# A change to a kernel

A Trainium2 kernel in raw Bass for eight cores. Each change is traced through the code before it is run; then its result is given, and at the end why.

## The inputs

From the reference program:

~~~python
D_MODEL = 1024
BATCH = 1
SEQ = 1024
DEPTH = 2
N_MIXERS = 3
ROPE_THETA = 500000.0
EPS = 1e-6
BLOCK = 128
A_HEADS = 16
A_KV_HEADS = 4
A_HEAD_DIM = D_MODEL // A_HEADS
A_ROT_DIM = A_HEAD_DIM // 4
A_WINDOW = 128
B_CONV_WIDTH = 3
C_HEADS = 16
C_NOPE_DIM = 64
C_ROPE_DIM = 32
C_V_DIM = 64
C_Q_RANK = 384
C_KV_RANK = 256
D_FF = ((8 * D_MODEL + 767) // 768) * 256
N_LAYERS_A = (DEPTH + N_MIXERS - 1) // N_MIXERS
N_LAYERS_B = (DEPTH + N_MIXERS - 2) // N_MIXERS
N_LAYERS_C = DEPTH // N_MIXERS
kernel_name = 'hybrid_swa_sink_shortconv_mla_swiglu'
_drawn_inputs = setup_inputs
def setup_inputs(seed: int = 0) -> dict:
    key = jax.random.key(seed)
    ks = jax.random.split(key, 24)
    d = D_MODEL
    out_scale = (2 * DEPTH) ** -0.5
    qkv_width = (A_HEADS + 2 * A_KV_HEADS) * A_HEAD_DIM
    dqk = C_NOPE_DIM + C_ROPE_DIM
    return {
        'x': _normal(ks[0], (BATCH, SEQ, d), 1.0),
        'positions': jax.random.randint(ks[1], (BATCH, 1), 0, 4096, dtype=jnp.int32) + jnp.arange(SEQ, dtype=jnp.int32)[None, :],
        'mix_norm': 1.0 + _normal(ks[2], (DEPTH, d), 0.02),
        'ffn_norm': 1.0 + _normal(ks[3], (DEPTH, d), 0.02),
        'a_w_qkv': _normal(ks[4], (N_LAYERS_A, d, qkv_width), d ** -0.5),
        'a_q_norm': 1.0 + _normal(ks[5], (N_LAYERS_A, A_HEAD_DIM), 0.02),
        'a_k_norm': 1.0 + _normal(ks[6], (N_LAYERS_A, A_HEAD_DIM), 0.02),
        'a_sinks': _normal(ks[7], (N_LAYERS_A, A_HEADS), 0.5),
        'a_w_o': _normal(ks[8], (N_LAYERS_A, A_HEADS * A_HEAD_DIM, d), (A_HEADS * A_HEAD_DIM) ** -0.5 * out_scale),
        'b_w_in': _normal(ks[9], (N_LAYERS_B, d, 3 * d), d ** -0.5),
        'b_conv_w': _normal(ks[10], (N_LAYERS_B, B_CONV_WIDTH, d), B_CONV_WIDTH ** -0.5),
        'b_w_out': _normal(ks[11], (N_LAYERS_B, d, d), d ** -0.5 * out_scale),
        'c_w_down': _normal(ks[12], (N_LAYERS_C, d, C_Q_RANK + C_KV_RANK + C_ROPE_DIM), d ** -0.5),
        'c_q_a_norm': 1.0 + _normal(ks[13], (N_LAYERS_C, C_Q_RANK), 0.02),
        'c_kv_a_norm': 1.0 + _normal(ks[14], (N_LAYERS_C, C_KV_RANK), 0.02),
        'c_w_q_up': _normal(ks[15], (N_LAYERS_C, C_Q_RANK, C_HEADS * dqk), C_Q_RANK ** -0.5),
        'c_w_kv_up': _normal(ks[16], (N_LAYERS_C, C_KV_RANK, C_HEADS * (C_NOPE_DIM + C_V_DIM)), C_KV_RANK ** -0.5),
        'c_q_norm': 1.0 + _normal(ks[17], (N_LAYERS_C, dqk), 0.02),
        'c_k_norm': 1.0 + _normal(ks[18], (N_LAYERS_C, dqk), 0.02),
        'c_w_o': _normal(ks[19], (N_LAYERS_C, C_HEADS * C_V_DIM, d), (C_HEADS * C_V_DIM) ** -0.5 * out_scale),
        'f_w_gate_up': _normal(ks[20], (DEPTH, d, 2 * D_FF), d ** -0.5),
        'f_w_down': _normal(ks[21], (DEPTH, D_FF, d), D_FF ** -0.5 * out_scale),
    }
def setup_inputs(seed=0):
    import zlib
    import numpy as np
    out = dict(_drawn_inputs(seed))
    spreads = {}
    factors = {'mix_norm': 3.528, 'ffn_norm': 4.784, 'a_q_norm': 8.0, 'a_k_norm': 8.0, 'a_sinks': 29.915}
    for name, (base, spread) in spreads.items():
        noise = np.random.default_rng([zlib.crc32(name.encode()), seed]).standard_normal(out[name].shape)
        drawn = base * np.exp(spread * noise) if base else spread * noise
        out[name] = jnp.asarray(drawn.astype(out[name].dtype))
    for name, factor in factors.items():
        out[name] = (out[name] * factor).astype(out[name].dtype)
    return out
~~~

## The kernel

This version passes the check below. Parts that the changes do not touch are left out, as marked.

~~~python
import concourse.bass as bass
import numpy as np
from concourse import mybir
F32 = mybir.dt.float32
F32R = mybir.dt.float32r
I32 = mybir.dt.int32
ALU = mybir.AluOpType
ACT = mybir.ActivationFunctionType
N_CORES = 8
P = 128
D = 1024
S = 1024
KT = D // P
OWN = S // N_CORES
CW = 3
HALO = CW - 1
EPS = 1e-6
FF = ((8 * D + 767) // 768) * 256
FF_TILES = FF // P
# ... lines 20 to 25 left out
FULL = OWN + HALO
CTX = FULL + WINDOW
T_CTX, T_FULL, T_OWN = slice(0, CTX), slice(CTX - FULL, CTX), slice(CTX - OWN, CTX)
QB = FULL // 2
# ... lines 30 to 33 left out
PIECE = 2048
# ... lines 35 to 40 left out
DN0 = GU0 + FF_TILES
CU = DN0 + FF_TILES // 2
BB = CU + KT
OUT = BB + KT // 2
GU1 = OUT + KT // 2
DN1 = GU1 + FF_TILES
N_PIECES = DN1 + FF_TILES // 2
PER_PIECE = PIECE // P
SLOTS = 13
RING = 4
AHEAD = RING
E_CU, E_BB = FF_TILES, FF_TILES + KT
MUL_FFN1, MUL_CONV = FF_TILES + KT // 2, FF_TILES
FF_PAIRS = FF_TILES // 2
# ... lines 55 to 59 left out
G_COLS = G_INV + 1
C_ID, C_PERM, C_ONE, C_HALF, C_MASK = 0, P, 2 * P, 2 * P + 1, 2 * P + 4
C_COLS = C_MASK + 2 * KB
HALF_X, HALF_W = PER_HALF * CTX, PER_HALF * 2 * P
# ... lines 64 to 69 left out
PASSES = ((0, 0), (0, 1), (1, 0))
class Sums:
    def __init__(self, first, kt, stage, before, banks):
        self.first, self.kt, self.stage, self.before, self.banks = first, kt, stage, before, banks
        self.pieces = KT * kt // PER_PIECE
    def at_piece_end(self, m):
        return self.kt * (m + 1) % PER_PIECE == 0
    def ended(self, m):
        if self.at_piece_end(m):
            return True, self.first + self.kt * (m + 1) // PER_PIECE
        return False, self.before + sum(not self.at_piece_end(i) for i in range(m + 1))
# ... lines 81 to 87 stand in the diff
        e = 2.0 ** (np.floor(np.log2(abs(x))) - bits + 1)
        out.append(np.round(x / e) * e)
        x -= out[-1]
    return out
TWO_PI = parts_of(2 * np.pi, 8, 4)
def head_of(i, t, half):
    return (2 * (i // 2) + half) * GRP + (i % 2) * 2 + t
def decoder_kernel(nc, ctx, t, out):
    base = (nc.sbuf_base + 127) // 128 * 128
    at = [0]
    def sb(name, shape, dt, over=None):
        size = int(np.prod(shape)) * 4
        offset = at[0] if over is None else over
        if over is None:
            at[0] += (size + 31) // 32 * 32
        return nc.alloc_sbuf_tensor_at(name, [P] + shape, dt, offset=int(base + offset))
    RAW = [sb(f"RAW{s}", [PIECE], F32) for s in range(SLOTS)]
    W_LO = [sb(f"W_LO{s}", [PIECE], F32R, over=4 * PIECE * s) for s in range(SLOTS)]
    W_HI = sb("W_HI", [RING, PIECE], F32R)
    first_at = []
    FIRST, XH, WK = [], [], []
    for h in range(2):
        first_at.append(at[0])
        FIRST.append(sb(f"FIRST{h}", [FIRST_COLS[h]], F32))
        WK.append(FIRST[h][:, 0:HALF_W].rearrange("p (k n) -> p k n", n=2 * P))
        XH.append(FIRST[h][:, HALF_W:HALF_W + HALF_X].rearrange("p (k n) -> p k n", n=CTX))
    GT = FIRST[0][:, HALF_W + HALF_X:HALF_W + HALF_X + G_COLS]
    xsq_at = at[0]
    XSQ = sb("XSQ", [KT, CTX], F32)
    PT = sb("PT", [3, 2, 4 * QB], F32, over=xsq_at)
    PAIR_ROW = (2 * CTX * 4 + 31) // 32 * 32
    h_at = at[0]
    H = sb("H", [KT, CTX], F32)
    HR = sb("HR", [2, KT, OWN], F32R, over=h_at)
    o_at = at[0]
    OH = sb("OH", [4, 2, FULL], F32)
    at[0] = o_at + 7424
    ROW = (CTX * 4 + 31) // 32 * 32
    ANG = sb("ANG", [2, CTX], F32, over=o_at)
    POSF, TURNS = sb("POSF", [CTX], F32, over=o_at + 3 * ROW), sb("TURNS", [CTX], F32, over=o_at + 4 * ROW)
    COS, SIN, RSB = sb("COS", [CTX], F32), sb("SIN", [CTX], F32), sb("RSB", [CTX], F32)
    TABLES = sb("TABLES", [C_AT + C_COLS], F32)
    CONST, POSI = TABLES[:, C_AT:C_AT + C_COLS], TABLES[:, 0:CTX].bitcast(I32)
    NEGS = sb("NEGS", [4 * N_UNITS], F32)
    FETCH = sb("FETCH", [1], F32)
    MH, NS = sb("MH", [12], F32), sb("NS", [2, 12], F32)
    NQ, NEGG = sb("NQ", [2], F32), sb("NEGG", [1], F32)
    KNS, QNS = sb("KNS", [2, 12], F32), sb("QNS", [4, 2, 8], F32)
    STAT = sb("STAT", [3, 5, 4], F32)
    attention = at[0]
    K2 = sb("K2", [2, CTX], F32, over=xsq_at + PAIR_ROW)
    KSQ = sb("KSQ", [2, CTX], F32, over=o_at + 5 * ROW)
    KG, K1, KR, VT = (sb(n, [2, CTX], F32) for n in "KG K1 KR VT".split())
    VTOK = sb("VTOK", [4, HKV * HD], F32, over=first_at[0])
    QSQ, Q1 = sb("QSQ", [2, 2, FULL], F32, over=first_at[1]), sb("Q1", [2, FULL], F32, over=first_at[1] + 4 * 4 * FULL)
    QG, Q2 = sb("QG", [2, 2, FULL], F32), sb("Q2", [2, FULL], F32)
    QR = sb("QR", [4, 2, FULL], F32)
    PR = sb("PR", [3, 4, KB], F32)
    at[0] = attention
    a_at = at[0]
    AR = sb("AR", [FF_TILES, 2, OWN], F32R)
    A = sb("A", [FF_TILES, FULL], F32, over=a_at)
# ... lines 150 to 155 stand in the diff
    IDN, PERM = CONST[:, C_ID:C_ID + P], CONST[:, C_PERM:C_PERM + P]
    ONE, HALVES = CONST[:, C_ONE:C_ONE + 1], CONST[:, C_HALF:C_HALF + 2]
    def sem(name):
        return ctx.enter_context(nc.semaphore(name))
    first_in, k_used, zeros_set = [sem(f"first_in{h}") for h in range(2)], sem("k_used"), sem("zeros_set")
    stg = [sem(f"stg{s}") for s in range(SLOTS)]
    s_tables, s_out = sem("s_tables"), sem("s_out")
    w_hi, w_split, w_used = sem("w_hi"), sem("w_split"), sem("w_used")
    mh_set, ang, trig, negs = sem("mh_set"), sem("ang"), sem("trig"), sem("negs")
    n_sq, n_acc, n_ss, n_mean, n_pow, n_bc, n_rs, n_hi, n_lo = (sem("n_" + s) for s in "sq acc ss mean pow bc rs hi lo".split())
    k_g, k_sq, k_ss, k_mean, k_pow, k_bc, k_rot, k_1, k_2, k_t, k_r = (
        sem("k_" + s) for s in "g sq ss mean pow bc rot 1 2 t r".split())
    q_g, q_sq, q_ss, q_mean, q_pow, q_rot, q_1, q_2, q_r = (sem("q_" + s) for s in "g sq ss mean pow rot 1 2 r".split())
    v_ev, v_tr, v_tok = sem("v_ev"), sem("v_tr"), sem("v_tok")
    a_sc, a_ttr, a_nm, a_exp, a_den, a_inv, a_pn, a_pt, a_ptc, a_pv = (
        sem("a_" + s) for s in "sc ttr nm exp den inv pn pt ptc pv".split())
    o_out, o_sum, x_add = sem("o_out"), sem("o_sum"), sem("x_add")
    e_rs = sem("e_rs")
# ... lines 174 to 185 stand in the diff
    NORM_BANK = 4
    T_BANKS, Y_BANK = (4, 5), 6
    HALF_D = (slice(0, D // 2), slice(D // 2, D))
    KBLK = CTX // 3
    def x_of(k):
        return XH[k // PER_HALF][:, k % PER_HALF]
    def width(s):
        return s.stop - s.start
    def q_off(tile, qt):
        return tile * FULL + qt * QB
    def sync_program(sp):
        for h in range(2):
            sp.dma_start(FIRST[h][:], t[f"first{h}"]).then_inc(first_in[h], 16)
        sp.dma_start(TABLES[:], t["tables"]).then_inc(s_tables, 16)
        for p in range(N_PIECES):
            if p >= SLOTS:
                sp.wait_ge(w_used, p - SLOTS + 1)
            sp.dma_start(RAW[p % SLOTS][:], t["weights"][p]).then_inc(stg[p % SLOTS], 16)
        for h in range(2):
            sp.wait_ge(out_ready, h + 1)
            sp.dma_start(out[:, HALF_D[h]], XT[:, HALF_D[h]]).then_inc(s_out, 16)
        sp.wait_ge(s_out, 32)
    def tensor_program(pe):
        mm = nc.tensor.matmul
        def norm_stats(n):
            tok, nb = NORM_TOKENS[n], NORM_BLOCKS[n]
            w, bank = width(tok) // nb, NORM_BANK if n else START_NORM
            pe.wait_ge(n_acc, SQ_STEPS + (KT - 1) * n)
            for b in range(nb):
                c0 = tok.start + b * w
                i = mm(PS[0:w, bank, 400 + b:401 + b], XSQ[:, 0, c0:c0 + w], ONE, start=True, stop=True)
            if n == 0:
                for qt in range(2):
                    c0 = T_FULL.start + qt * QB
                    i = mm(PS[0:QB, bank, 404 + qt:405 + qt], XSQ[:, 0, c0:c0 + QB], ONE, start=True, stop=True)
            i.then_inc(n_ss, 1)
        def norm_spread(n):
            tok, nb = NORM_TOKENS[n], NORM_BLOCKS[n]
            w, bank = width(tok) // nb, NORM_BANK if n else START_NORM
            pe.wait_ge(n_pow, n + 1)
            for b in range(nb):
                i = mm(PS[:, bank, b * w:(b + 1) * w], NS[0:w, 1, b:b + 1].broadcast_to([w, P]), IDN[0:w, 0:w],
                       start=True, stop=True)
            i.then_inc(n_bc, 1)
        def product(p, bank, col, tok, fresh=None, at=0):
            n = width(tok)
            for k in range(KT):
                if fresh is not None:
                    pe.wait_ge(n_hi, KT * fresh + k + 1)
                c = k * 256 + col
                i = mm(PS[:, bank, at:at + n], RAW[p % SLOTS][:, c:c + P], H[:, k, tok], start=(k == 0), stop=(k == KT - 1))
            return i
        def down_part(sums, m, first, end, operand, n, ready):
            for k in range(first, end):
                q = m * sums.kt + k
                p, c = sums.first + q // PER_PIECE, q % PER_PIECE * P
                if q % PER_PIECE == 0:
                    loaded(p)
                if m == 0 or first or end < sums.kt:
                    pe.wait_ge(*ready(k))
                i = mm(PS[:, sums.banks[m % 3], 0:n], RAW[p % SLOTS][:, c:c + P], operand(k),
                       start=(k == 0), stop=(k == sums.kt - 1))
                if q % PER_PIECE == PER_PIECE - 1:
                    i.then_inc(w_used, 1)
                elif k == sums.kt - 1:
                    i.then_inc(d_done, 1)
        def down(sums, operand, n, ready, first=0):
            for m in range(first, KT):
                if m >= 3:
                    pe.wait_ge(x_add, KT * sums.stage + m - 2)
                down_part(sums, m, 0, sums.kt, operand, n, ready)
# ... lines 257 to 263 stand in the diff
                if k % PER_HALF == 0:
                    pe.wait_ge(first_in[k // PER_HALF], 16)
                for tile in range(2):
                    i = mm(PS[:, tile, 0:CTX], WK[k // PER_HALF][:, k % PER_HALF, tile * P:(tile + 1) * P], H[:, k, T_CTX],
                           start=(k == 0), stop=(k == KT - 1))
            i.then_inc(k_used, 1)
        def keys_rotated():
            pe.wait_ge(s_tables, 16)
            pe.wait_ge(k_g, 1)
            for tile in range(2):
                i = mm(PS[:, PT_BANKS[tile], 0:CTX], PERM, KG[:, tile, :], start=True, stop=True)
            i.then_inc(k_rot, 1)
        def keys_stats():
            pe.wait_ge(k_sq, 1)
            for b in range(3):
                for tile in range(2):
                    c = 4 * b + 2 * tile
                    i = mm(PS[0:KBLK, K_STATS, c:c + 2], KSQ[:, tile, b * KBLK:(b + 1) * KBLK], HALVES, start=True, stop=True)
            i.then_inc(k_ss, 1)
        def keys_spread():
            pe.wait_ge(k_2, 1)
            pe.wait_ge(k_pow, 1)
            for tile in range(2):
                for b in range(3):
                    for half in range(2):
                        c = 4 * b + 2 * tile + half
                        f = KNS[0:KBLK, 1, c:c + 1].broadcast_to([KBLK, HD])
                        i = mm(PS[HD * half:HD * half + HD, PT_BANKS[tile], b * KBLK:(b + 1) * KBLK], f, IDN[0:KBLK, 0:KBLK],
                               start=True, stop=True)
            i.then_inc(k_bc, 1)
        def queries(i, tile):
# ... lines 295 to 301 left out
            m = product(TQ[i], Q_BANKS[i], tile * P, T_FULL, at=tile * FULL)
            if tile:
                m.then_inc(w_used, 1)
# ... lines 305 to 314 left out
        def context_values(tile):
# ... lines 316 to 318 left out
            else:
                pe.wait_ge(n_rs, 1)
# ... lines 321 to 323 left out
            if tile:
                i.then_inc(w_used, 1)
# ... lines 326 to 373 left out
        def attended(i, first, end):
# ... lines 375 to 377 left out
            for m in range(first, end):
# ... lines 379 to 382 left out
                for t in range(2):
                    c, at = t * D + m * P, m % 3 * FULL
                    j = mm(PS[:, OUT_BANKS[b], at:at + FULL], RAW[(TO + i) % SLOTS][:, c:c + P], OH[:, i, t, :],
                           start=(i == 0 and t == 0 and m % 3 == 0), stop=(i == 3 and t == 1 and m in (2, 5, KT - 1)))
                if m == KT - 1:
                    j.then_inc(w_used, 1)
# ... lines 389 to 451 left out
        def gated(p, e, cols, tok, norm=None, between=None):
            loaded(p)
            if e >= E_BB + 3:
                pe.wait_ge(mul_done, MUL_CONV + e - E_BB - 2)
            elif e >= 3:
                pe.wait_ge(e_rs, e - 2)
            product(p, SETS[e % 3], cols[0], tok, norm)
# ... lines 459 to 479 stand in the diff
                pe.wait_ge(n_mean, 4)
            if q >= 2:
                pe.wait_ge(act_lo, q - 1)
# ... lines 483 to 512 stand in the diff
            last = n == FF_TILES // 2 - 1
            for f, h in [(0, 0), (1, 0), (0, 1), (1, 1)]:
                k = 2 * n + f
                pe.wait_ge(act_lo, n + 1)
                for w, a in PASSES:
                    c = f * D + h * (D // 2)
                    i = mm(PS[:, Y_BANK + h, :], AR[:, k, a, :], weight(p, w)[:, c:c + D // 2],
                           start=(k == 0 and (w, a) == PASSES[0]), stop=(k == FF_TILES - 1 and (w, a) == PASSES[-1]))
                if last and (f, h) == (1, 0):
                    i.then_inc(y_half, 1)
            i.then_inc(w_used, 1)
            if n == 0:
                inner_transposed(FF_PAIRS - 1)
    def scalar_program(act):
        def op(dst, src, f=ACT.Copy, **kw):
            return nc.scalar.activation(dst, src, f, **kw)
        def split_hi(p):
# ... lines 530 to 541 stand in the diff
        def down(sums):
            for i in range(sums.pieces):
                for m in sums.tiles_of(i):
                    act.wait_ge(x_add, KT * sums.stage + m + 1)
                    operand_hi(sums.stage + 1, m)
        act.wait_ge(mh_set, 1)
        op(FETCH[:], MH[:, 0:1])
        for h in range(2):
            act.wait_ge(first_in[h], 16)
            for k in range(PER_HALF * h, PER_HALF * (h + 1)):
                operand_hi(0, k)
        def queries_taken(i):
            act.wait_ge(w_used, TQ[i] + 1)
# ... lines 555 to 561 left out
            op(QG[:, i % 2, :, :], q, scale=NEGG[:]).then_inc(q_g, 1)
            op(QSQ[:, i % 2, :, :], q, ACT.Square).then_inc(q_sq, 1)
        act.wait_ge(k_used, 1)
        op(KG[:], PS[:, 0:2, 0:CTX], scale=GT[:, G_K:G_K + 1]).then_inc(k_g, 1)
        op(KSQ[:], PS[:, 0:2, 0:CTX], ACT.Square).then_inc(k_sq, 1)
# ... lines 567 to 576 left out
        def exponentials(u):
            act.wait_ge(a_nm, u + 1)
            for j in range(4):
                op(PR[0:QB, u % 3, j, :], PR[0:QB, u % 3, j, :], ACT.Exp, scale=-1.0, bias=STAT[0:QB, u % 3, 0, j:j + 1],
                   accum_out=STAT[0:QB, u % 3, 2, j:j + 1])
# ... lines 582 to 614 left out
        for m in range(KT):
            act.wait_ge(x_add, m + 1)
            operand_hi(1, m)
        for j in range(FF_TILES):
# ... lines 619 to 621 left out
            if j >= 2:
                act.wait_ge(mul_done, j - 1)
            op(SG[:, j % 2, 0:FULL], SUM[:, j % 2, 0, :], ACT.Silu).then_inc(silu_done, 1)
        down(SUMS_F0)
        def first_tap(j):
            act.wait_ge(z_done, j + 1)
            if j:
                act.wait_ge(y_step, CW * j)
            op(Y[:, j, :], Z[:, j % 2, 0:OWN], scale=GT[:, G_CONV + j:G_CONV + j + 1]).then_inc(y_step, 1)
        for j in range(KT):
            if j:
# ... lines 633 to 644 stand in the diff
        act.wait_ge(n_pow, 4)
        for q in range(FF_PAIRS):
            p = GU1 + 2 * q
# ... lines 648 to 663 stand in the diff
                transposed_hi(FF_PAIRS - 1)
    def vector_program(dve):
        tt, ts, stt = nc.vector.tensor_tensor, nc.vector.tensor_scalar, nc.vector.scalar_tensor_tensor
# ... lines 667 to 674 stand in the diff
            dve.wait_ge(n_ss, n + 1)
            bank = NORM_BANK if n else START_NORM
            i = ts(NS[0:w, 0, 0:nb], PS[0:w, bank, 400:400 + nb], 1.0 / D, EPS, ALU.mult, ALU.add)
            if n == 0:
                i = ts(NQ[0:QB, :], PS[0:QB, bank, 404:406], 1.0 / D, EPS, ALU.mult, ALU.add)
            i.then_inc(n_mean, 1)
# ... lines 681 to 687 stand in the diff
        r, quarter = ANG[:, 0, :], ANG[:, 1, :]
        reduction = [lambda: nc.vector.tensor_copy(POSF[:], POSI[:]),
                     lambda: ts(r, POSF[:], GT[:, G_INV:G_INV + 1], None, ALU.mult),
                     lambda: ts(TURNS[:], r, 1 / (2 * np.pi), None, ALU.mult),
                     lambda: ts(TURNS[:], TURNS[:], ROUND, None, ALU.add),
                     lambda: ts(TURNS[:], TURNS[:], -ROUND, None, ALU.add)]
        for part in TWO_PI:
            reduction.append(lambda part=part: stt(r, TURNS[:], -float(part), r, ALU.mult, ALU.add))
        reduction += [lambda: ts(r, r, PI_IN, -PI_IN, ALU.min, ALU.max),
                      lambda: stt(quarter, r, -1.0, r, ALU.mult, ALU.max),
                      lambda: ts(quarter, quarter, -1.0, float(np.float32(np.pi / 2)), ALU.mult, ALU.add)]
# ... lines 699 to 707 left out
        while half > 1:
# ... lines 709 to 713 left out
            tt(XSQ[:, 0:half, :], XSQ[:, 0:half, :], XSQ[:, half:2 * half, :], ALU.add).then_inc(n_acc, 1)
        def keys_sine():
            dve.wait_ge(trig, 2)
            dve.wait_ge(k_rot, 1)
            tt(K2[:], PS[:, PT_BANKS[0]:PT_BANKS[1] + 1, 0:CTX], SIN[:].unsqueeze(1).broadcast_to([P, 2, CTX]),
               ALU.mult).then_inc(k_2, 1)
        def keys_mean():
            dve.wait_ge(n_mean, 1)
            dve.wait_ge(k_ss, 1)
            by_block = "p (b c) -> p b c"
            stt(KNS[0:KBLK, 0, :].rearrange(by_block, b=3), NS[0:KBLK, 0, 0:3].unsqueeze(2).broadcast_to([KBLK, 3, 4]), HD * EPS,
                PS[0:KBLK, K_STATS, 0:12].rearrange(by_block, b=3), ALU.mult, ALU.add).then_inc(k_mean, 1)
        def keys_added():
            dve.wait_ge(k_1, 1)
            dve.wait_ge(k_2, 1)
            tt(K1[:], K1[:], K2[:], ALU.add).then_inc(k_t, 1)
        def keys_normed():
            dve.wait_ge(k_t, 1)
            dve.wait_ge(k_bc, 1)
            stt(KR[:], K1[:], float(HD ** 0.5), PS[:, PT_BANKS[0]:PT_BANKS[1] + 1, 0:CTX], ALU.mult, ALU.mult).then_inc(k_r, 1)
        def queries_sine(i):
# ... lines 735 to 737 left out
            tt(Q2[:], PS[:, Q_BANKS[i], 0:2 * FULL].rearrange("p (t n) -> p t n", t=2),
               SIN[:, T_FULL].unsqueeze(1).broadcast_to([P, 2, FULL]), ALU.mult).then_inc(q_2, 1)
        def queries_mean(i):
            by_block = "p (b c) -> p b c"
            stt(QNS[0:QB, i, 0, :].rearrange(by_block, b=2), NQ[0:QB, :].unsqueeze(2).broadcast_to([QB, 2, 4]), HD * EPS,
                PS[0:QB, Q_BANKS[i], 400:408].rearrange(by_block, b=2), ALU.mult, ALU.add).then_inc(q_mean, 1)
        def queries_added(i):
            dve.wait_ge(q_1, i + 1)
            dve.wait_ge(q_2, i + 1)
            tt(QR[:, i, :, :], Q1[:], Q2[:], ALU.add).then_inc(q_r, 1)
# ... lines 748 to 751 left out
        def context_scaled():
            dve.wait_ge(w_used, TV + 1)
            dve.wait_ge(n_rs, 1)
            tt(VT[:], PS[:, 2:4, 0:CTX], RSB[:].unsqueeze(1).broadcast_to([P, 2, CTX]), ALU.mult).then_inc(v_ev, 1)
# ... lines 756 to 761 left out
        def masked(u):
# ... lines 763 to 767 left out
            for j in range(4):
                half, qt = j // 2, j % 2
                f = 4 * qt + 2 * tile + half
                nc.vector.tensor_tensor_reduce(
                    out=PR[0:QB, u % 3, j, :], in0=PS[0:QB, S_BANKS[half], qt * KB:(qt + 1) * KB],
                    in1=CONST[0:QB, C_MASK + qt * KB:C_MASK + (qt + 1) * KB], scale=QNS[0:QB, i, 1, f:f + 1],
                    scalar=NEGS[0:QB, 4 * u + j:4 * u + j + 1], op0=ALU.add, op1=ALU.min,
                    accum_out=STAT[0:QB, u % 3, 0, j:j + 1]).then_inc(a_ttr, 1)
            dve.wait_ge(a_ttr, 4 * (u + 1))
            tt(STAT[0:QB, u % 3, 1, :], STAT[0:QB, u % 3, 0, :], NEGS[0:QB, 4 * u:4 * u + 4], ALU.subtract).then_inc(a_nm, 1)
        def denominators(u):
            dve.wait_ge(a_exp, u + 1)
            tt(STAT[0:QB, u % 3, 2, :], STAT[0:QB, u % 3, 2, :], STAT[0:QB, u % 3, 3, :], ALU.add).then_inc(a_den, 1)
# ... lines 781 to 797 left out
            masked(u)
            denominators(u)
        def down(sums, tok):
            n = width(tok)
            for i in range(sums.pieces):
                for m in sums.tiles_of(i):
# ... lines 804 to 812 stand in the diff
            dve.wait_ge(w_used, p + 1)
            tt(SUM[:, e % 2, :, :], PS[:, SETS[e % 3]:SETS[e % 3] + 2, 0:FULL],
               RSB[:, T_FULL].unsqueeze(1).broadcast_to([P, 2, FULL]), ALU.mult).then_inc(e_rs, 1)
        for b, tiles in enumerate(OUT_TILES):
            dve.wait_ge(*((o_sum, 1), (o_sum, 2), (w_used, TO + 4))[b])
            for h in range(2):
                ms = [m for m in range(tiles.start, tiles.stop) if m // PER_HALF == h]
                if ms:
                    x = XH[h][:, ms[0] % PER_HALF:ms[-1] % PER_HALF + 1, T_FULL]
                    at, n = ms[0] % 3 * FULL, len(ms)
                    tt(x, x, PS[:, OUT_BANKS[b], at:at + n * FULL].rearrange("p (m n) -> p m n", n=FULL), ALU.add).then_inc(x_add, n)
        norm_mean(1)
        for j in range(FF_TILES):
            if j >= 2:
                dve.wait_ge(mul_done, j - 1)
            scaled(GU0 + j, j, 1 if j == 0 else None)
            dve.wait_ge(silu_done, j + 1)
            tt(A[:, j, :], SG[:, j % 2, 0:FULL], SUM[:, j % 2, 1, :], ALU.mult).then_inc(mul_done, 1)
        down(SUMS_F0, T_FULL)
        norm_mean(2)
        def taps(j):
            for i in range(1, CW):
                dve.wait_ge(y_step, CW * j + i)
                tap = GT[:, G_CONV + i * KT + j:G_CONV + i * KT + j + 1]
                stt(Y[:, j, :], Z[:, j % 2, i:i + OWN], tap, Y[:, j, :], ALU.mult, ALU.add).then_inc(y_step, 1)
        for j in range(KT):
            if j >= 2:
                dve.wait_ge(z_done, j - 1)
            scaled(CU + j, E_CU + j, 2 if j == 0 else None)
# ... lines 842 to 848 stand in the diff
            dve.wait_ge(w_used, BB + c + 1)
            dve.wait_ge(y_rs, 2 * c + 2)
# ... lines 851 to 863 stand in the diff
                split_lo(p + AHEAD)
                transposed_lo(q - 1)
            dve.wait_ge(silu_done, FF_TILES + q + 1)
            if q >= 2:
                dve.wait_ge(t_done, q - 1)
            stt(A32[:, q % 2, :, :].rearrange("p f n -> p (f n)"), PS[:, q % 4, 2 * P:4 * P], NS[:, 1, 0:1], SG[:, q % 2, :],
                ALU.mult, ALU.mult).then_inc(mul_done, 1)
            if q == 0:
                split_lo(p + AHEAD)
            split_lo(p + 1 + AHEAD)
        for n in range(FF_TILES // 2):
            split_lo(DN1 + n + AHEAD)
            if n == 0:
                transposed_lo(FF_PAIRS - 1)
        for h in range(2):
            dve.wait_ge(*((y_half, 1), (w_used, N_PIECES))[h])
            tt(XT[:, HALF_D[h]], XT[:, HALF_D[h]], PS[:, Y_BANK + h, :], ALU.add).then_inc(out_ready, 1)
    def pool_program(pool):
        tt, ts = nc.gpsimd.tensor_tensor, nc.gpsimd.tensor_scalar
# ... lines 883 to 885 left out
        def squares(n, k):
            tok = NORM_TOKENS[n]
            tt(XSQ[:, k, tok], x_of(k)[:, tok], x_of(k)[:, tok], ALU.mult).then_inc(n_sq, 1)
        def norm_pow(n):
            nb = NORM_BLOCKS[n]
            w = width(NORM_TOKENS[n]) // nb
            pool.wait_ge(n_mean, n + 1)
            tt(NS[0:w, 1, 0:nb], NS[0:w, 0, 0:nb], MH[0:w, 0:nb], ALU.pow).then_inc(n_pow, 1)
# ... lines 894 to 897 left out
        def queries_cosine(i):
# ... lines 899 to 901 left out
            tt(Q1[:], QG[:, i % 2, :, :], COS[:, T_FULL].unsqueeze(1).broadcast_to([P, 2, FULL]), ALU.mult).then_inc(q_1, 1)
        def queries_power(i):
            pool.wait_ge(q_mean, i + 1)
            tt(QNS[0:QB, i, 1, :], QNS[0:QB, i, 0, :], MH[0:QB, 0:8], ALU.pow).then_inc(q_pow, 1)
        def normed(u):
            pool.wait_ge(a_inv, u + 1)
            tt(PR[0:QB, u % 3, :, :], PR[0:QB, u % 3, :, :], STAT[0:QB, u % 3, 4, :].unsqueeze(2).broadcast_to([QB, 4, KB]),
               ALU.mult).then_inc(a_pn, 1)
        pool.wait_ge(k_g, 1)
        pool.wait_ge(trig, 2)
        tt(K1[:], KG[:], COS[:].unsqueeze(1).broadcast_to([P, 2, CTX]), ALU.mult).then_inc(k_1, 1)
        pool.wait_ge(k_mean, 1)
        tt(KNS[0:KBLK, 1, :], KNS[0:KBLK, 0, :], MH[0:KBLK, :], ALU.pow).then_inc(k_pow, 1)
        queries_cosine(0)
        norm_pow(0)
# ... lines 917 to 929 left out
        def down_squares(stage):
            n, tok = stage + 1, NORM_TOKENS[stage + 1]
            for m in range(KT):
                pool.wait_ge(x_add, KT * stage + m + 1)
                squares(n, m)
                if m:
                    pool.wait_ge(n_sq, KT * n + m + 1)
                    if m > 1:
                        pool.wait_ge(n_acc, SQ_STEPS + (KT - 1) * (n - 1) + m - 1)
                    tt(XSQ[:, 0, tok], XSQ[:, 0, tok], XSQ[:, m, tok], ALU.add).then_inc(n_acc, 1)
            norm_pow(stage + 1)
        down_squares(0)
        down_squares(1)
        def conv_scaled(j):
            pool.wait_ge(y_step, CW * (j + 1))
            tt(Y[:, j, :], Y[:, j, :], RSB[:, T_OWN], ALU.mult).then_inc(y_rs, 1)
        for j in range(KT):
            e = E_CU + j
            pool.wait_ge(e_rs, e + 1)
            if j >= 2:
                pool.wait_ge(y_step, CW * (j - 1))
            tt(Z[:, j % 2, :], SUM[:, e % 2, 0, :], SUM[:, e % 2, 1, :], ALU.mult).then_inc(z_done, 1)
# ... lines 952 to 958 stand in the diff
    block.scalar(scalar_program)
    block.vector(vector_program)
    block.tensor(tensor_program)
def by_rows(w):
    return w.reshape(-1, P, w.shape[1]).transpose(1, 0, 2).reshape(P, -1)
def in_turn(w):
    tiles = w.reshape(-1, P, KT, P).transpose(1, 2, 0, 3).reshape(P, -1)
    return list(tiles.reshape(P, -1, PIECE).transpose(1, 0, 2))
def weight_pieces(a_w_qkv, a_w_o, b_w_in, b_w_out, f_w_gate_up, f_w_down):
    pieces = [None] * N_PIECES
    def cols(w, at, n):
        return w[:, at:at + n]
    wqkv, wo, win, wout = a_w_qkv[0], a_w_o[0], b_w_in[0], b_w_out[0]
    kv = HKV * HD
    pieces[TV] = by_rows(cols(wqkv, HQ * HD + kv, kv))
    order = []
    for i in range(4):
        heads = [head_of(i, t, half) for t in range(2) for half in range(2)]
        pieces[TQ[i]] = by_rows(np.concatenate([cols(wqkv, h * HD, HD) for h in heads], 1))
        order += heads
    wo = np.concatenate([wo[h * HD:(h + 1) * HD] for h in order], 0)
    for i in range(4):
        pieces[TO + i] = by_rows(wo[2 * P * i:2 * P * (i + 1)])
# ... lines 982 to 996 stand in the diff
    inv = np.float32(THETA) ** (-np.arange(0, ROT, 2, dtype=np.float32) / np.float32(ROT))
    for head in range(0, P, HD):
        c[head:head + ROT, 0] = np.tile(inv, 2)
    return c
def shape_constants(core):
    c = np.zeros((P, C_COLS), np.float32)
# ... lines 1003 to 1010 left out
    for qt in range(2):
        key_token = core * OWN - (CTX - OWN) + KEY0 + QB * qt + k
# ... lines 1013 to 1015 left out
def kernel(x, positions, mix_norm, ffn_norm, a_w_qkv, a_q_norm, a_k_norm, a_sinks, a_w_o, b_w_in, b_conv_w, b_w_out,
# ... lines 1017 to 1027 left out
    before = CTX - OWN
    xt = np.concatenate([np.zeros((D, before), np.float32), asnp(x)[0].T], 1)
    pos = np.concatenate([np.zeros(before, np.int32), asnp(positions)[0]])
    maps = []
    for core in range(N_CORES):
        c0 = core * OWN
# ... lines 1034 to 1051 left out
~~~

## The check

Each version is built for the chip and then run in the instruction-level simulator with its race detector on. The run must end, and the outputs must be finite and agree with the reference within bounds. A version can fail by a data race, a semaphore race, a deadlock, NaN or inf, wrong values, a read of memory that it has not written, or a refusal by the build. The simulator fills memory that was never written with NaN and refuses most reads of bytes that still belong to an earlier tile.

## Change 1, to the kernel above

~~~diff
--- before.py
+++ after.py
@@ -81,7 +81,7 @@
     def tiles_of(self, i):
         return [m for m in range(KT) if (self.kt * (m + 1) - 1) // PER_PIECE == i]
 SUMS_F0 = Sums(DN0, FF_TILES, 1, 0, (5, 6, 7))
-SUMS_C = Sums(OUT, KT, 2, SUMS_F0.ended(KT - 2)[1], (5, 6, 7))
+OUT_AT = FF_TILES - KT
 def parts_of(x, bits, n):
     out = []
     for _ in range(n):
@@ -150,6 +150,8 @@
     SUM = sb("SUM", [2, 2, FULL], F32)
     A32, SG = sb("A32", [2, 2, OWN], F32, over=first_at[0]), sb("SG", [2, 2 * OWN], F32, over=first_at[1])
     XT = sb("XT", [D], F32, over=xsq_at + PAIR_ROW)
+    XSQ2 = sb("XSQ2", [D // 2], F32, over=xsq_at)
+    SS = sb("SS", [2], F32)
     Y = sb("Y", [KT, OWN], F32, over=o_at)
     Z = sb("Z", [2, FULL], F32, over=first_at[1] + 2080)
     PS = nc.alloc_psum_tensor("PS", [P, 8, 512], F32)
@@ -174,12 +176,14 @@
     silu_done, mul_done, act_hi, act_lo = sem("silu_done"), sem("mul_done"), sem("act_hi"), sem("act_lo")
     z_done, y_step, y_rs, d_done = sem("z_done"), sem("y_step"), sem("y_rs"), sem("d_done")
     xt_tr, xt_done, t_done, y_half, out_ready = sem("xt_tr"), sem("xt_done"), sem("t_done"), sem("y_half"), sem("out_ready")
+    c_hi, c_lo, o_half, xt_sum, xn_tr, xt_sq = (sem(n) for n in "c_hi c_lo o_half xt_sum xn_tr xt_sq".split())
     S_BANKS, PT_BANKS, O_BANK = (0, 1), (4, 5), 6
     K_STATS, START_NORM = 2, 3
     Q_BANKS = (7, 6, 7, 3)
     OUT_BANKS = (2, 7, 3)
     OUT_TILES = (slice(0, 3), slice(3, 6), slice(6, KT))
     SETS = (0, 2, 5)
+    XT_BANKS, N_BANKS = (7, 4), (4, 5)
     NORM_TOKENS = (T_CTX, T_FULL, T_FULL, T_OWN)
     NORM_GAIN = (G_MIX, G_FFN, G_MIX + KT, G_FFN + KT)
     NORM_BLOCKS = (3, 2, 2, 1)
@@ -257,7 +261,7 @@
         def loaded(p):
             pe.wait_ge(stg[p % SLOTS], 16 * (p // SLOTS + 1))
         def split(p):
-            pe.wait_ge(w_split, p - GU1 + 1)
+            pe.wait_ge(w_split, p - OUT + 1)
         def keys():
             for k in range(KT):
                 pe.wait_ge(n_hi, k + 1)
@@ -459,21 +463,45 @@
             if between:
                 between()
             product(p, SETS[e % 3] + 1, cols[1], tok).then_inc(w_used, 1)
+        def own_transposed():
+            pe.wait_ge(n_rs, 3)
+            for m in range(KT):
+                i = nc.tensor.transpose(PS[:, XT_BANKS[m // 4], m % 4 * P:(m % 4 + 1) * P], x_of(m)[:, T_OWN], IDN)
+            i.then_inc(xt_tr, 1)
         def gated_tiles(first, e, count, tok, norm=None):
             for j in range(count):
                 beside = (lambda: norm_stats(norm), lambda: norm_spread(norm))[j - 1] if norm and 1 <= j < 3 else None
+                if norm == 2 and j == KT // 2:
+                    beside = own_transposed
                 gated(first + j, e + j, (0, P), tok, norm if j == 0 else None, beside)
         gated_tiles(GU0, 0, FF_TILES, T_FULL, 1)
         pe.wait_ge(e_rs, FF_TILES - 1)
         down(SUMS_F0, lambda k: A[:, k, :], FULL, lambda k: (mul_done, k + 1))
         gated_tiles(CU, E_CU, KT, T_FULL, 2)
         gated_tiles(BB, E_BB, KT // 2, T_OWN)
-        c_operand = (lambda k: A[:, k, 0:OWN], OWN, lambda k: (mul_done, MUL_CONV + k // 2 + 1))
+        def weight(p, w):
+            return W_LO[p % SLOTS][:] if w else W_HI[:, (p - OUT) % RING, :]
+        def sum_transposed(h):
+            pe.wait_ge(xt_sum, h + 1)
+            if h == 0:
+                pe.wait_ge(xt_done, 2)
+            for k in range(4 * h, 4 * h + 4):
+                i = nc.tensor.transpose(PS[:, N_BANKS[h], k % 4 * P:(k % 4 + 1) * P], XT[:, k * P:(k + 1) * P], IDN)
+            i.then_inc(xn_tr, 1)
         pe.wait_ge(mul_done, MUL_CONV + 3)
-        for first, end in ((0, KT - 2), (KT - 2, KT)):
-            for m in range(3):
-                down_part(SUMS_C, m, first, end, *c_operand)
-        down(SUMS_C, *c_operand, 3)
+        for c in range(4):
+            h, p = c // 2, OUT + c
+            split(p)
+            for k in range(4 * (c % 2), 4 * (c % 2) + 4):
+                if h == 0:
+                    pe.wait_ge(c_lo, k // 2 + 1)
+                for w, a in PASSES:
+                    at = k % 4 * (D // 2)
+                    i = mm(PS[:, Y_BANK + h, :], AR[:, OUT_AT + k, a, :], weight(p, w)[:, at:at + D // 2],
+                           start=(k == 0 and (w, a) == PASSES[0]), stop=(k == KT - 1 and (w, a) == PASSES[-1]))
+            i.then_inc(w_used, 1)
+            if c == 2:
+                sum_transposed(0)
         def inner_transposed(q):
             pe.wait_ge(mul_done, MUL_FFN1 + q + 1)
             if q == 0:
@@ -483,30 +511,29 @@
             for f in range(2):
                 i = nc.tensor.transpose(PS[:, T_BANKS[q % 2], f * P:(f + 1) * P], A32[:, q % 2, f, :], IDN)
             i.then_inc(t_done, 1)
-        def weight(p, w):
-            return W_LO[p % SLOTS][:] if w else W_HI[:, (p - GU1) % RING, :]
-        for q in range(FF_PAIRS):
+        def pair_half(p, q, h):
+            split(p)
+            if q >= 4 and h == 0:
+                pe.wait_ge(mul_done, MUL_FFN1 + q - 3)
+            for k in range(KT // 2 * h, KT // 2 * (h + 1)):
+                if q == 0:
+                    pe.wait_ge(n_lo, k + 1)
+                for w, a in PASSES:
+                    c = 4 * P * (k % (KT // 2))
+                    i = mm(PS[:, q % 4, :], HR[:, a, k, :], weight(p, w)[:, c:c + 4 * P],
+                           start=(k == 0 and (w, a) == PASSES[0]), stop=(k == KT - 1 and (w, a) == PASSES[-1]))
+            i.then_inc(w_used, 1)
+        pair_half(GU1, 0, 0)
+        sum_transposed(1)
+        pair_half(GU1 + 1, 1, 0)
+        pair_half(GU1 + 2, 0, 1)
+        pair_half(GU1 + 3, 1, 1)
+        inner_transposed(0)
+        for q in range(2, FF_PAIRS):
             for h in range(2):
-                p = GU1 + 2 * q + h
-                split(p)
-                if q >= 4 and h == 0:
-                    pe.wait_ge(mul_done, MUL_FFN1 + q - 3)
-                for k in range(KT // 2 * h, KT // 2 * (h + 1)):
-                    if q == 0:
-                        pe.wait_ge(n_lo, k + 1)
-                    for w, a in PASSES:
-                        c = 4 * P * (k % (KT // 2))
-                        i = mm(PS[:, q % 4, :], HR[:, a, k, :], weight(p, w)[:, c:c + 4 * P],
-                               start=(k == 0 and (w, a) == PASSES[0]), stop=(k == KT - 1 and (w, a) == PASSES[-1]))
-                i.then_inc(w_used, 1)
-                if q and h == 0:
+                pair_half(GU1 + 2 * q + h, q, h)
+                if h == 0:
                     inner_transposed(q - 1)
-            if q == 0:
-                norm_stats(3)
-                for m in range(KT):
-                    i = nc.tensor.transpose(PS[:, Y_BANK + m // 4, m % 4 * P:(m % 4 + 1) * P], x_of(m)[:, T_OWN], IDN)
-                i.then_inc(xt_tr, 1)
-        pe.wait_ge(xt_done, 1)
         for n in range(FF_TILES // 2):
             p = DN1 + n
             split(p)
@@ -530,12 +557,13 @@
             if p >= N_PIECES:
                 return
             act.wait_ge(stg[p % SLOTS], 16 * (p // SLOTS + 1))
-            if p >= GU1 + RING:
+            if p >= OUT + RING:
                 act.wait_ge(w_used, p - RING + 1)
-            op(W_HI[:, (p - GU1) % RING, :], RAW[p % SLOTS][:]).then_inc(w_hi, 1)
+            op(W_HI[:, (p - OUT) % RING, :], RAW[p % SLOTS][:]).then_inc(w_hi, 1)
         def operand_hi(n, k):
             tok, g = NORM_TOKENS[n], NORM_GAIN[n] + k
-            op(HR[:, 0, k, :] if n == 3 else H[:, k, tok], x_of(k)[:, tok], scale=GT[:, g:g + 1]).then_inc(n_hi, 1)
+            x = PS[:, N_BANKS[k // 4], k % 4 * P:(k % 4 + 1) * P] if n == 3 else x_of(k)[:, tok]
+            op(HR[:, 0, k, :] if n == 3 else H[:, k, tok], x, scale=GT[:, g:g + 1]).then_inc(n_hi, 1)
         def factors(n):
             act.wait_ge(n_bc, n + 1)
             op(RSB[:, NORM_TOKENS[n]], PS[:, NORM_BANK if n else START_NORM, 0:width(NORM_TOKENS[n])]).then_inc(n_rs, 1)
@@ -633,12 +661,37 @@
                 first_tap(j - 1)
             if j == 0:
                 factors(2)
+            if j == KT // 2 + 1:
+                act.wait_ge(xt_tr, 1)
+                for h in range(2):
+                    op(XT[:, HALF_D[h]], PS[:, XT_BANKS[h], :]).then_inc(xt_done, 1)
             if j >= KT - 2:
-                split_hi(GU1 + j - (KT - 2))
+                split_hi(OUT + j - (KT - 2))
         first_tap(KT - 1)
-        for c in range(2, RING):
-            split_hi(GU1 + c)
-        down(SUMS_C)
+        def conv_hi(c):
+            act.wait_ge(mul_done, MUL_CONV + c + 1)
+            op(AR[:, OUT_AT + 2 * c:OUT_AT + 2 * c + 2, 0, :], A[:, 2 * c:2 * c + 2, 0:OWN]).then_inc(c_hi, 1)
+        def sum_squared(h):
+            act.wait_ge(xt_sum, h + 1)
+            op(XSQ2[:], XT[:, HALF_D[h]], ACT.Square, scale=D ** -0.5, accum_out=SS[:, h:h + 1]).then_inc(xt_sq, 1)
+        def normed_hi(h):
+            act.wait_ge(xn_tr, h + 1)
+            for k in range(4 * h, 4 * h + 4):
+                operand_hi(3, k)
+        split_hi(OUT + 2)
+        conv_hi(0)
+        split_hi(OUT + 3)
+        conv_hi(1)
+        conv_hi(2)
+        conv_hi(3)
+        split_hi(GU1)
+        split_hi(GU1 + 1)
+        sum_squared(0)
+        normed_hi(0)
+        split_hi(GU1 + 2)
+        split_hi(GU1 + 3)
+        normed_hi(1)
+        sum_squared(1)
         def transposed_hi(q):
             act.wait_ge(t_done, q + 1)
             op(AR[:, 2 * q:2 * q + 2, 0, :], PS[:, T_BANKS[q % 2], 0:2 * P].rearrange("p (f n) -> p f n", f=2)).then_inc(act_hi, 1)
@@ -648,16 +701,13 @@
             if q:
                 split_hi(p + AHEAD)
                 transposed_hi(q - 1)
-            act.wait_ge(w_used, p + 2)
+            act.wait_ge(w_used, p + (3 if q == 0 else 4 if q == 1 else 2))
             if q >= 2:
                 act.wait_ge(mul_done, MUL_FFN1 + q - 1)
             op(SG[:, q % 2, :], PS[:, q % 4, 0:2 * P], ACT.Silu, scale=NS[:, 1, 0:1]).then_inc(silu_done, 1)
             if q == 0:
                 split_hi(p + AHEAD)
             split_hi(p + 1 + AHEAD)
-            if q == 1:
-                act.wait_ge(xt_tr, 1)
-                op(XT[:].rearrange("p (h n) -> p h n", h=2), PS[:, Y_BANK:Y_BANK + 2, :]).then_inc(xt_done, 1)
         for n in range(FF_TILES // 2):
             split_hi(DN1 + n + AHEAD)
             if n == 0:
@@ -667,8 +717,8 @@
         def split_lo(p):
             if p >= N_PIECES:
                 return
-            dve.wait_ge(w_hi, p - GU1 + 1)
-            tt(W_LO[p % SLOTS][:], RAW[p % SLOTS][:], W_HI[:, (p - GU1) % RING, :].bitcast(F32), ALU.subtract).then_inc(w_split, 1)
+            dve.wait_ge(w_hi, p - OUT + 1)
+            tt(W_LO[p % SLOTS][:], RAW[p % SLOTS][:], W_HI[:, (p - OUT) % RING, :].bitcast(F32), ALU.subtract).then_inc(w_split, 1)
         def norm_mean(n):
             nb = NORM_BLOCKS[n]
             w = width(NORM_TOKENS[n]) // nb
@@ -681,7 +731,7 @@
         def operand_lo(k):
             g = NORM_GAIN[3] + k
             dve.wait_ge(n_hi, KT * 3 + k + 1)
-            stt(HR[:, 1, k, :], x_of(k)[:, T_OWN], GT[:, g:g + 1], HR[:, 0, k, :].bitcast(F32), ALU.mult, ALU.subtract).then_inc(n_lo, 1)
+            stt(HR[:, 1, k, :], PS[:, N_BANKS[k // 4], k % 4 * P:(k % 4 + 1) * P], GT[:, g:g + 1], HR[:, 0, k, :].bitcast(F32), ALU.mult, ALU.subtract).then_inc(n_lo, 1)
         dve.wait_ge(first_in[0], 16)
         ts(NEGS[:], GT[:, G_SINK:G_SINK + 4 * N_UNITS], -1.0, None, ALU.mult).then_inc(negs, 1)
         ts(NEGG[:], GT[:, G_Q:G_Q + 1], -1.0, None, ALU.mult).then_inc(negs, 1)
@@ -804,9 +854,6 @@
                     piece_ended, count = sums.ended(m)
                     dve.wait_ge(w_used if piece_ended else d_done, count)
                     tt(x_of(m)[:, tok], x_of(m)[:, tok], PS[:, sums.banks[m % 3], 0:n], ALU.add).then_inc(x_add, 1)
-                if sums is SUMS_C:
-                    for m in sums.tiles_of(i):
-                        operand_lo(m)
         def scaled(p, e, norm=None):
             if norm:
                 dve.wait_ge(n_rs, norm + 1)
@@ -842,7 +889,11 @@
             if j:
                 taps(j - 1)
             if j >= KT - 2:
-                split_lo(GU1 + j - (KT - 2))
+                split_lo(OUT + j - (KT - 2))
+        def conv_lo(c):
+            dve.wait_ge(c_hi, c + 1)
+            tt(AR[:, OUT_AT + 2 * c:OUT_AT + 2 * c + 2, 1, :], A[:, 2 * c:2 * c + 2, 0:OWN],
+               AR[:, OUT_AT + 2 * c:OUT_AT + 2 * c + 2, 0, :].bitcast(F32), ALU.subtract).then_inc(c_lo, 1)
         for c in range(KT // 2):
             if c == 0:
                 taps(KT - 1)
@@ -851,13 +902,28 @@
             b = SETS[(E_BB + c) % 3]
             tt(A[:, 2 * c:2 * c + 2, 0:OWN], PS[:, b:b + 2, 0:OWN], Y[:, 2 * c:2 * c + 2, :], ALU.mult).then_inc(mul_done, 1)
             if c < 2:
-                split_lo(GU1 + 2 + c)
-        down(SUMS_C, T_OWN)
+                split_lo(OUT + 2 + c)
+            conv_lo(c)
+        def summed(h):
+            dve.wait_ge(w_used, OUT + 2 * h + 2)
+            tt(XT[:, HALF_D[h]], XT[:, HALF_D[h]], PS[:, Y_BANK + h, :], ALU.add).then_inc(xt_sum, 1)
+        dve.wait_ge(xt_done, 2)
+        split_lo(GU1)
+        summed(0)
+        for k in range(4):
+            operand_lo(k)
+        split_lo(GU1 + 1)
+        summed(1)
+        split_lo(GU1 + 2)
+        for k in range(4, KT):
+            operand_lo(k)
+        split_lo(GU1 + 3)
+        dve.wait_ge(xt_sq, 2)
+        ts(NS[:, 0, 0:1], SS[:, 0:1], SS[:, 1:2], EPS, ALU.add, ALU.add).then_inc(n_mean, 1)
         def transposed_lo(q):
             dve.wait_ge(act_hi, q + 1)
             tt(AR[:, 2 * q:2 * q + 2, 1, :], PS[:, T_BANKS[q % 2], 0:2 * P].rearrange("p (f n) -> p f n", f=2),
                AR[:, 2 * q:2 * q + 2, 0, :].bitcast(F32), ALU.subtract).then_inc(act_lo, 1)
-        norm_mean(3)
         for q in range(FF_PAIRS):
             p = GU1 + 2 * q
             if q:
@@ -952,7 +1018,7 @@
             if j:
                 conv_scaled(j - 1)
         conv_scaled(KT - 1)
-        down_squares(2)
+        norm_pow(3)
     block = ctx.enter_context(nc.Block())
     block.sync(sync_program)
     block.gpsimd(pool_program)
@@ -982,15 +1048,17 @@
     for j in range(FF_TILES):
         pieces[GU0 + j] = by_rows(np.concatenate([cols(f_w_gate_up[0], j * P, P), cols(f_w_gate_up[0], FF + j * P, P)], 1))
     for q in range(FF_PAIRS):
+        at = (GU1 + q, GU1 + q + 2) if q < 2 else (GU1 + 2 * q, GU1 + 2 * q + 1)
         pair = np.concatenate([cols(f_w_gate_up[1], 2 * q * P, 2 * P), cols(f_w_gate_up[1], FF + 2 * q * P, 2 * P)], 1)
-        pieces[GU1 + 2 * q], pieces[GU1 + 2 * q + 1] = by_rows(pair[:D // 2]), by_rows(pair[D // 2:])
+        pieces[at[0]], pieces[at[1]] = by_rows(pair[:D // 2]), by_rows(pair[D // 2:])
     pieces[DN0:DN0 + FF_TILES // 2] = in_turn(f_w_down[0])
     pieces[DN1:DN1 + FF_TILES // 2] = list(by_rows(f_w_down[1]).reshape(P, -1, PIECE).transpose(1, 0, 2))
     for j in range(KT):
         pieces[CU + j] = by_rows(np.concatenate([cols(win, D + j * P, P), cols(win, 2 * D + j * P, P)], 1))
     for c in range(KT // 2):
         pieces[BB + c] = by_rows(cols(win, 2 * P * c, 2 * P))
-    pieces[OUT:OUT + KT // 2] = in_turn(wout)
+    for c in range(4):
+        pieces[OUT + c] = by_rows(wout[D // 2 * (c % 2):D // 2 * (c % 2 + 1), D // 2 * (c // 2):D // 2 * (c // 2 + 1)])
     return np.stack(pieces), by_rows(cols(wqkv, HQ * HD, kv)).reshape(P, 2, HALF_W)
 def frequencies():
     c = np.zeros((P, 1), np.float32)
~~~

### Trace

1. The diff, in order, with KT=8, FF_TILES=22, FF_PAIRS=11, MUL_CONV=22, MUL_FFN1=26, GU1=OUT+4:
 - `SUMS_C` goes; `OUT_AT`=14.
 - New SBUF: `XSQ2` at xsq_at (2048 B), `SS` (8 B).
 - New semaphores: c_hi, c_lo, o_half, xt_sum, xn_tr, xt_sq. New bank tuples: XT_BANKS (7,4), N_BANKS (4,5).
 - `split`, `split_hi` and `split_lo` count from OUT.
 - PE: `own_transposed` in CU tile 4; OUT product in split form into banks 6 and 7; `sum_transposed`; `pair_half` with pairs 0 and 1 interleaved; norm_stats(3) removed.
 - ACT: XT copies at j=5, `conv_hi`, `sum_squared`, `normed_hi`; operand_hi(3) reads PSUM; silu wait 3/4/2.
 - DVE: operand_lo reads PSUM; `conv_lo`, `summed`, n_mean from SS.
 - Pool: down_squares(2) becomes norm_pow(3).
 - Host: GU1 pieces 0 to 3 and the OUT pieces are rearranged.

2. AR over A. AR row k starts at 1024k B, so rows 14 to 21 span 14336 to 22528. A ends at 22·130·4=11440. Can conv_hi overwrite an A row still to be read? No, the ranges are disjoint. AR[0:2] is written by transposed_hi(0) only after PE has passed `pe.wait_ge(c_lo, k // 2 + 1)` up to 4, so the A reads are over.

3. XSQ2 and XT. XSQ2 ends at 2048. With CTX=258 (an assumption, since WINDOW is not printed), PAIR_ROW is 2080, so XT begins beyond it. XT overlays XSQ rows; their last readers are norm 2's, and `pe.wait_ge(n_rs, 3)` followed by xt_tr puts them before ACT's copy. XSQ2 is written twice by ACT as scratch and read by nobody. ScalarE's queue is strict FIFO, and the Trainium skill does not say more about two such writes.

4. own_transposed, banks 7 and 4. Bank 4 last held norm_spread(2), read by factors(2), which gives n_rs 3; closed. Bank 7 held SUMS_F0 tiles 2 and 5; product with fresh=2 waits n_hi up to 24, so all stage-1 x_add are past. No CU or BB set (0/1, 2/3, 5/6) touches 7 or 4. At j=4 `beside` becomes own_transposed, and j=1 and j=2 keep stats and spread.

5. OUT product. Bank 6 was read by DVE for BB c=2 (e=32, set 5/6), closed by `pe.wait_ge(mul_done, MUL_CONV + 3)`. Bank 7 is first written at c=2, before sum_transposed(0) waits for xt_done. Is ACT's XT read finished? ACT performs it at j=5, before split_hi(OUT) at j=6; DVE waits w_hi 1, and PE waits w_split 1. The ScalarE queue is FIFO, and norm_mean(0) likewise puts its increment only on its second write. Host piece c has rows half c%2 and columns half c//2, matching k from 4(c%2) and bank 6+c//2.

6. Conv splits. ACT order: split_hi(OUT), OUT+1, OUT+2, conv_hi(0), OUT+3, conv_hi(1..3). DVE: c=0 multiplies, split_lo(OUT+2) at w_hi 3, conv_lo(0) at c_hi 1; c=1 split_lo(OUT+3) at w_hi 4. No cycle. Ring: split_hi(GU1) waits w_used OUT+1, meaning piece OUT is consumed.

7. Sums and norm. summed(0) waits w_used OUT+2; PE c=1 needs c_lo 4, already issued by DVE. sum_transposed(0) gives xn_tr 1, then n_hi 25 to 28, then n_lo 1 to 4, then pair_half(GU1). sum_transposed(1) needs xt_sum 2, which needs w_used OUT+4, already reached. Then n_hi 29 to 32 and n_lo 5 to 8. xt_sq 2 leads to n_mean 4, which leads to n_pow 4. SS holds sum(x²)/D because scale is D**-0.5. These waits all close.

8. Bank 4 reads. DVE's operand_lo(k) waits only n_hi 24+k+1 while ACT goes on to operand_hi(3,k+1) in the same bank: `PS[:, N_BANKS[k // 4], ...]` on both engines. The Trainium skill's PSUM page says two engines reading one bank × quadrant at once raise PSUM_COLLISION on the chip. No byte is written in this pair, so whether the simulator's detector counts it is not settled here. It stays a possible fault that depends on timing.

9. Reordered pairs. Host: q=0 is at GU1 and GU1+2; q=1 is at GU1+1 and GU1+3. PE calls pair_half(GU1,0,0), (GU1+1,1,0), (GU1+2,0,1), (GU1+3,1,1). They agree. Each call ends with one w_used increment, so w_used is p+1 once piece p is consumed.

10. The silu wait: `act.wait_ge(w_used, p + (3 if q == 0 else 4 if q == 1 else 2))`, p = GU1+2q.
 - q=0: GU1+3, meaning GU1..GU1+2 are consumed. Pair 0's last piece is GU1+2; exact.
 - q=2: p=GU1+4, wait GU1+6, pieces to GU1+5; exact.
 - q=1: p=GU1+2, wait GU1+6, again pieces to GU1+5. Pair 1's last piece is GU1+3, for which GU1+4 suffices. Is the later wait only slow, or circular?

11. PE after pair_half(GU1+3): inner_transposed(0) waits mul_done 27 and n_mean 4. ACT q=0 passes at w_used GU1+3, DVE multiplies, mul_done=27. Then the loop has q=2, h=0: pair_half(GU1+4) needs split count 9; ACT's split_hi(GU1+4) and DVE's split_lo(GU1+4) run in their q=0 trips. It has no mul_done wait, since q<4. w_used becomes GU1+5. Next comes `if h == 0: inner_transposed(q - 1)`, that is inner_transposed(1): `pe.wait_ge(mul_done, MUL_FFN1 + q + 1)` = 28.

12. Who gives mul_done 28? DVE's q=1 multiplication, behind `dve.wait_ge(silu_done, FF_TILES + q + 1)` = 24. Silu for q=1 is ACT's, behind w_used GU1+6. The increment to GU1+6 comes from pair_half(GU1+5, 2, 1), issued on PE after inner_transposed(1). PE waits for DVE, DVE for ACT, ACT for PE. Could another increment fill the count? All w_used increments before this point are one per piece in piece order, and all remaining ones lie behind PE's blocked wait. Nor can PE pass: mul_done stands at 22+4+1=27.

13. Other places. N_BANKS against T_BANKS: PE has waited n_lo 8 before writing bank 4 again. Final Y_BANK writes follow xt_sum 2. For q≥3 the silu wait of p+2 is met by pair_half(…,q,1), and PE's next inner_transposed(q) comes one piece later, so there is no cycle there.

14. Weighing. The cycle of steps 11 and 12 is met on every schedule: PE holds at mul_done 28, DVE at silu_done 24, ACT at w_used GU1+6. The two-engine reads of bank 4 come earlier but contain no write and depend on timing and on what the detector counts. The forecast is a deadlock in the first pairs of the second feed-forward block.

Verdict before the run: it deadlocks (chance of passing: 3 in 100).

### Result

The version failed with a data race.

~~~text
PsumBankConflict: PSUM bank conflict (core 0): DVE READ(PS) and the earlier Activation READ(PS) both use PSUM bank 4, partitions 0-31, and nothing orders them: the earlier instruction is Activation instruction #142 and engine DVE is only synchronized with Activation instructions through #139.
Prior Instruction I-751 : ACT Activation out=[dt.float32r@HR_81_set+384:[[2048, 128], [1, 128]]] in=[dt.float32@PS_set+2432:[[4096, 128], [1, 128]], 0, dt.float32@FIRST0_76_set+2083:[[2147, 128], [1, 1]], 0] func=ActivationFunctionType.Copy  update:S[n_hi]++1
Current Instruction I-1312 : DVE TensorScalarPtr wait:S[n_hi]>=25 out=[dt.float32r@HR_81_set+1024:[[2048, 128], [1, 128]]] in=[dt.float32@PS_set+2048:[[4096, 128], [1, 128]], dt.float32@FIRST0_76_set+2080:[[2147, 128], [1, 1]], dt.float32@HR_81_set:[[2048, 128], [1, 128]]] op0=AluOpType.mult reverse0=False op1=AluOpType.subtract reverse1=False apply_transpose=False is_tensor_scalar_addr=False is_scalar_tensor_tensor=True is_tensor_tensor_scan=False negate_second_output=False  update:S[n_lo]++1
~~~

## Trying a fix

Step 8 found it: DVE's `operand_lo(0)`, released at n_hi 25 (#139), reads bank 4 beside ACT #142, `operand_hi(3, 3)`. The repair here is to hold each half until its four ACT reads end. Steps 10 to 12 found the deadlock behind it: q=1 silu needs only GU1+4.

~~~diff
--- before.py
+++ after.py
@@ -702,5 +702,5 @@
                 split_hi(p + AHEAD)
                 transposed_hi(q - 1)
-            act.wait_ge(w_used, p + (3 if q == 0 else 4 if q == 1 else 2))
+            act.wait_ge(w_used, p + (3 if q == 0 else 2))
             if q >= 2:
                 act.wait_ge(mul_done, MUL_FFN1 + q - 1)
@@ -731,5 +731,5 @@
         def operand_lo(k):
             g = NORM_GAIN[3] + k
-            dve.wait_ge(n_hi, KT * 3 + k + 1)
+            dve.wait_ge(n_hi, KT * 3 + 4 * (k // 4 + 1))
             stt(HR[:, 1, k, :], PS[:, N_BANKS[k // 4], k % 4 * P:(k % 4 + 1) * P], GT[:, g:g + 1], HR[:, 0, k, :].bitcast(F32), ALU.mult, ALU.subtract).then_inc(n_lo, 1)
         dve.wait_ge(first_in[0], 16)
~~~

DVE now waits for n_hi 28 before bank 4 and 32 before bank 5. ACT reaches 28 without n_lo, and 32 needs only n_lo 4 through `pair_half(GU1, 0, 0)`, so no cycle arises. The q=1 silu passes at GU1+4, reached before `inner_transposed(1)`. The remaining risk is a fault in a left-out line; it weighs little. Chance of passing: 85 in 100.

The patched version passed the check.

The run confirms that the two edits together pass the check, so the order of the bank 4 and bank 5 reads is complete; it was not run on a chip, and neither edit was run alone. The wait cures the fault. It gives up the overlap of DVE's `operand_lo` with ACT's later `operand_hi` tiles of the same half, which PSUM forbids in one bank. The two XSQ2 writes of step 3 raised nothing.

## Why change 1 failed

The deciding rule is in the Trainium skill (PSUM page) and in the message: two engines in one bank × quadrant must be ordered, reads against reads included. Before the change both engines read `x_of(k)` in SBUF, where the wait per tile was enough.

The second rule concerns liveness: a wait must not ask for a count whose increment is issued behind an instruction that itself depends on that wait.

A chip would be harmed by the first fault too if the reads overlap: the page measured an error status and mostly wrong data for ScalarE read against VectorE read.

The trace in hindsight. Step 8 stood on the fault and let it go. It said "No byte is written in this pair, so whether the simulator's detector counts it is not settled here." The PSUM page that step cites counts reads against reads, and the check looks for missing order, so timing does not excuse the pair. Step 14 ranked it below the deadlock, although those reads come before the GU1+6 wait and are unordered on every schedule. Step 7's "These waits all close" holds only for liveness; it did not ask which bank each wait protects.

The cycle in steps 10 to 12 recounts correctly, but the reported run stopped at the conflict, so no run showed the deadlock. The patched version lacks it: `act.wait_ge(w_used, p + (3 if q == 0 else 2))` asks for GU1+4 at q=1.

To carry over. When a change moves an operand that ScalarE and VectorE both read from SBUF into PSUM, check every pair of their accesses, reads against reads included, by bank × quadrant, because a wait per tile does not order them against the other engine's later tiles in the same bank.
